# A change to a kernel

A Trainium2 kernel in raw Bass. Each change is traced through the code before it is run; then its result is given, and at the end why.

## The inputs

From the reference program:

~~~python
D_MODEL = 1024
BATCH = 1
SEQ = 256
DEPTH = 2
N_MIXERS = 4
ALPHA = (2 * DEPTH) ** 0.25
BETA = (8 * DEPTH) ** -0.25
LN_EPS = 1e-5
ML_HEADS = 4
ML_DV = D_MODEL // ML_HEADS
ML_DK = ML_DV // 2
ML_CHUNK = 64
ML_IN = 2 * ML_HEADS * ML_DK + 2 * D_MODEL + 4 * ML_HEADS
GLA_HEADS = 4
GLA_DK = D_MODEL // 2 // GLA_HEADS
GLA_DV = D_MODEL // GLA_HEADS
GLA_RANK = 16
GLA_TAU = 16.0
GLA_CHUNK = 32
GLA_IN = 2 * GLA_HEADS * GLA_DK + 2 * D_MODEL + 2 * GLA_RANK
LRU_WIDTH = D_MODEL
LRU_BLOCKS = 4
LRU_BW = LRU_WIDTH // LRU_BLOCKS
CONV_WIDTH = 4
LRU_C = 8.0
LRU_IN = 2 * LRU_WIDTH
MLA_HEADS = 8
MLA_NOPE = 128
MLA_ROPE = 64
MLA_DV = 128
MLA_Q_RANK = 384
MLA_KV_RANK = 256
MLA_IN = MLA_Q_RANK + MLA_KV_RANK + MLA_ROPE
ROPE_THETA = 10000.0
Q_BLOCK = 128
N_EXPERTS = 16
EXPERT_FF = 1024
CAPACITY_FACTOR = 2
N_MLSTM = (DEPTH - 0 + N_MIXERS - 1) // N_MIXERS
N_GLA = (DEPTH - 1 + N_MIXERS - 1) // N_MIXERS
N_LRU = (DEPTH - 2 + N_MIXERS - 1) // N_MIXERS
HEAD_DIM = 64
def setup_inputs(seed=0):
    out = dict(first_inputs(seed))
    for name, value in second_inputs(seed + 1).items():
        if name != "x":
            out[name + "_2"] = value
    return out
def setup_inputs(seed=0):
    import zlib
    import numpy as np
    out = dict(_drawn_inputs(seed))
    spreads = {}
    factors = {'mlstm_norm_g': 8.0,
     'gla_gate_b': 5.971,
     'gla_norm_g': 8.0,
     'pool_scale_2': 8.0,
     'subln_g_2': 8.0}
    for name, (base, spread) in spreads.items():
        noise = np.random.default_rng([zlib.crc32(name.encode()), seed]).standard_normal(out[name].shape)
        drawn = base * np.exp(spread * noise) if base else spread * noise
        out[name] = __import__('jax').numpy.asarray(drawn.astype(out[name].dtype))
    for name, factor in factors.items():
        out[name] = (out[name] * factor).astype(out[name].dtype)
    return out
~~~

## The kernel

This version passes the check below. Parts that the changes do not touch are left out, as marked.

~~~python
import math
from contextlib import ExitStack
import numpy as np
import concourse.bass as bass
import concourse.mybir as mybir
from concourse.alu_op_type import AluOpType as ALU
ACT = mybir.ActivationFunctionType
AX = mybir.AxisListType
F32 = mybir.dt.float32
F32R = mybir.dt.float32r
U32 = mybir.dt.uint32
U8 = mybir.dt.uint8
P = 128
SEQ, D = 256, 1024
NT = SEQ // P
KD = D // P
# ... lines 17 to 19 left out
HALF = 512
HEADS = 4
# ... lines 22 to 24 left out
NE, FF, CAP = 16, 1024, 32
GROUP = 4
NGROUP = NE // GROUP
SLOTS_E = GROUP * CAP
WINDOWS = (2, 4, 8, 16)
A_HEADS, HD = 8, 64
V_DIM = 2 * HD
# ... lines 32 to 37 left out
MOE_RING = 16
# ... lines 39 to 74 left out
    def __init__(self, n, slot, landed, lag, n_step=0, landed_step=0):
        self.n, self.slot, self.landed, self.lag = n, slot, landed, lag
# ... lines 77 to 86 left out
        self.last = [slot - RING for slot in range(MOE_RING)]
# ... lines 88 to 91 left out
        self.last[s] = self.n
# ... lines 93 to 113 left out
def program(nc, a, out, upto=8):
    ctx = ExitStack()
    with ctx:
        def sb(name, cols, dt=F32):
            return ctx.enter_context(nc.sbuf_tensor(name, [P, cols], dt))
        def sem(name):
            return ctx.enter_context(nc.semaphore(name))
# ... lines 121 to 139 left out
        stats = sb("stats", 64)
        mv = sb("mv", 16)
        std, rstd, nmr = sb("std", 8), sb("rstd", 8), sb("nmr", 8)
        small = sb("small", 128)
# ... lines 144 to 153 left out
        eye16 = cst[0:NE, C_EYE:C_EYE + NE * CAP]
        eps = cst[:, C_EPS:C_EPS + 1]
        x3, y3 = (t[:, :].rearrange("p (i d) -> p i d", i=NT) for t in (x_tok, y))
# ... lines 157 to 160 left out
        ps = [ctx.enter_context(nc.psum_tensor(f"bank{b}", [P, HALF], F32)) for b in range(8)]
# ... lines 162 to 165 left out
        def slot(u, k):
            return slots[u.slot].rearrange("p (k n) -> p k n", k=k)
# ... lines 168 to 171 left out
        moe_u[0] = st.loop(NGROUP, [1] * MOE_UNITS, MOE_RING)
        gla_u = st.units(16)
        moe_u[1] = st.loop(NGROUP, [1] * MOE_UNITS, MOE_RING)
        pool_u = st.unit()
        def ffn_units():
            return st.units(2), st.loop(5, [1, 1, 1, 0] * 2), st.unit()
        ffn_u = [ffn_units(), None]
        att_u = st.units(16)
        ffn_u[1] = ffn_units()
        slot_landed = [sem(f"slot{s}_landed") for s in range(MOE_RING)]
# ... lines 182 to 188 stand in the diff
        rel_out, rel_in = sem("rel_out"), sem("rel_in")
        var_ready, std_ready, rstd_ready = sem("var_ready"), sem("std_ready"), sem("rstd_ready")
        xhat_act, xhat_vec = sem("xhat_act"), sem("xhat_vec")
        xT_psum, xT_act, xT_vec = sem("xT_psum"), sem("xT_act"), sem("xT_vec")
# ... lines 193 to 198 left out
            def link(ins):
                count[0] += 1
                ins.then_inc(s, 1)
                eng.wait_ge(s, count[0])
            return link
        RESIDUALS = (0, 2, 4, 5, 6, 7)
        def ln_vector(dve, link, n, half=None, tile1=None):
            def add(i, c):
                cc = slice(c * HALF, (c + 1) * HALF)
                return nc.vector.scalar_tensor_tensor(y3[:, i, cc], x3[:, i, cc], ALPHA, ps[4 + 2 * c + i][:, :],
                                                      ALU.mult, ALU.add)
            def statistics(i, c):
                return nc.vector.bn_stats(stats[:, i * 12 + c * 6:i * 12 + c * 6 + 6], y3[:, i, c * HALF:(c + 1) * HALF])
            def inverse_std(i):
                dve.wait_ge(std_ready, NT * n + i + 1)
                link(nc.vector.reciprocal(rstd[:, i:i + 1], std[:, i:i + 1]))
                nc.vector.scalar_tensor_tensor(nmr[:, i:i + 1], mv[:, 2 * i:2 * i + 1], -1.0, rstd[:, i:i + 1],
                                               ALU.mult, ALU.mult).then_inc(rstd_ready, 1)
            if n:
                dve.wait_ge(x_ready, NT * n)
            rest = (0, 1)
            if half:
                rest = (1,)
                dve.wait_ge(*half)
                for i in range(NT):
                    ins = add(i, 0)
                link(ins)
                for i in range(NT):
                    statistics(i, 0)
            for i in range(NT):
                if tile1:
                    if i == 0:
                        dve.wait_ge(tile0_done, RESIDUALS.index(n) + 1)
                    else:
                        dve.wait_ge(*tile1)
                    for c in rest:
                        ins = add(i, c)
# ... lines 236 to 244 stand in the diff
            nc.vector.tensor_scalar(y3[:, 1, :], y3[:, 1, :], rstd[:, 1:2], nmr[:, 1:2],
                                    ALU.mult, ALU.add).then_inc(xhat_vec, 1)
        def ln_scalar(act, n):
            for i in range(NT):
# ... lines 249 to 251 left out
                if i == 0:
                    act.wait_ge(rstd_ready, NT * n + 1)
                    nc.scalar.activation(y3[:, 0, :], y3[:, 0, :], ACT.Identity, bias=nmr[:, 0:1],
                                         scale=rstd[:, 0:1]).then_inc(xhat_act, 1)
        def ln_gpsimd(pool, link, n, g_row, b_row):
# ... lines 257 to 262 left out
            for i in range(NT):
                pool.wait_ge((xhat_act, xhat_vec)[i], n + 1)
                nc.gpsimd.tensor_tensor(x3[:, i, :], y3[:, i, :], gb[:, 0:D], ALU.mult).then_inc(y_free, 1)
                pool.wait_ge(y_free, NT * n + i + 1)
                nc.gpsimd.tensor_tensor(x3[:, i, :], x3[:, i, :], gb[:, D:2 * D], ALU.add).then_inc(x_ready, 1)
        T_INDEX = (0, 1, 2, 3, None, 4, 5, 6)
        SPLIT = (0, 2, 5, 6, 7)
        def transpose_x(pe, gen):
# ... lines 271 to 280 stand in the diff
                    if i and k % 2:
                        last.then_inc(xT_psum, 1)
        def xT_scalar(act, gen):
            for k in range(KD) if gen in SPLIT else (0, 1, 4, 5):
                act.wait_ge(xT_psum, KD // 2 * T_INDEX[gen] + k // 2 + 1)
                src = ps[k // 2][:, k % 2 * SEQ:(k % 2 + 1) * SEQ]
                if gen:
                    g, b = ln_col(gen - 1)
                    nc.scalar.activation(xT3[:, k, :], src, ACT.Identity, bias=ln_cols[:, b + k:b + k + 1],
                                         scale=ln_cols[:, g + k:g + k + 1]).then_inc(xT_act, 1)
                else:
                    nc.scalar.activation(xT3[:, k, :], src, ACT.Copy).then_inc(xT_act, 1)
        def xT_vector(dve, gen):
            if gen in SPLIT:
                split_T(dve, "x", gen, xT3, xT_act, xT_acts(gen) - KD)
                return
            for k in (2, 3, 6, 7):
                dve.wait_ge(xT_psum, KD // 2 * T_INDEX[gen] + k // 2 + 1)
                src = ps[k // 2][:, k % 2 * SEQ:(k % 2 + 1) * SEQ]
                if gen:
                    g, b = ln_col(gen - 1)
                    nc.vector.tensor_scalar(xT3[:, k, :], src, ln_cols[:, g + k:g + k + 1],
                                            ln_cols[:, b + k:b + k + 1], ALU.mult, ALU.add).then_inc(xT_vec, 1)
                else:
                    nc.vector.tensor_copy(xT3[:, k, :], src).then_inc(xT_vec, 1)
# ... lines 306 to 308 left out
        def split_T(dve, kind, m, src, ready, before):
            n = split_before(kind, m)
            for b in range(4):
                c = slice(2 * b, 2 * b + 2)
                dve.wait_ge(ready, before + 2 * b + 2)
                nc.vector.tensor_copy(xT_hi3[:, c, :], src[:, c, :]).then_inc(xhi_vec, 1)
                dve.wait_ge(xhi_vec, n + b + 1)
                nc.vector.tensor_tensor(xT_lo3[:, c, :], src[:, c, :], xT_hi3[:, c, :].bitcast(F32),
                                        ALU.subtract).then_inc(xlo_ready, 1)
        def xT_acts(gen):
            return sum((KD if g in SPLIT else KD // 2) for g in range(gen + 1) if T_INDEX[g] is not None)
        def xT_vecs(gen):
            return sum(0 if g in SPLIT else KD // 2 for g in range(gen + 1) if T_INDEX[g] is not None)
        def wait_xT(eng, gen):
            eng.wait_ge(xT_act, xT_acts(gen))
            eng.wait_ge(xT_vec, xT_vecs(gen))
# ... lines 325 to 336 left out
        def token_major(pe, us, i, bank):
            for n, u in enumerate(us):
                pe.wait_ge(slot_landed[u.slot], u.landed)
# ... lines 340 to 344 left out
            if i == NT - 1:
                last.then_inc(unit_done, 2)
        def mixer_sync(sp, us, w_in, w_out, n_feature):
            n = 0
            for src, blocks in ((w_in, 6), (w_out, 2)):
                src = src.rearrange("(k p) n -> p k n", p=P)
                for b in range(blocks):
                    for half in range(2):
                        u = us[n]
                        wait_free(sp, u)
                        if n < 2 * n_feature:
                            part = src[:, :, b * HALF + half * 256:b * HALF + (half + 1) * 256]
                        else:
                            part = src[:, half * KD // 2:(half + 1) * KD // 2, b * HALF:(b + 1) * HALF]
                        sp.dma_start(slot(u, part.shape[1]), part).then_inc(slot_landed[u.slot], 16)
                        n += 1
        def wait_free(sp, u):
            if u.free_at() > 0:
                sp.wait_ge(unit_done, u.free_at())
# ... lines 364 to 385 left out
        def split_hi(act, u, g, raw, buf, at, first=False):
            act.wait_ge(slot_landed[u.slot], u.landed_at(g))
# ... lines 388 to 390 left out
            nc.scalar.activation(dst, raw, ACT.Copy).then_inc(hi_ready, 1)
# ... lines 392 to 395 left out
        class Mixer:
# ... lines 397 to 404 left out
            def done(self, c):
# ... lines 406 to 412 left out
            def products(self, pe, c, todo, operand):
                pe.wait_ge(split_ready, self.at + c + 1)
                for n, (dst, cols, act_at, start, stop, weights_first) in enumerate(todo):
                    if operand and (start or act_at[1] % 2 == 0):
                        pe.wait_ge(xlo_ready, split_before(*operand) + act_at[1] // 2 + 1)
                    for p, (wp, xp) in enumerate(PARTS):
# ... lines 419 to 421 left out
                        if c % 2 and n == 0 and p == 0:
                            last.then_inc(unit_done, 1 + (self.frees if c == self.count - 1 else 0))
# ... lines 424 to 462 left out
        neglam, lam_e, sub_g = small[:, 54:55], small[:, 56:58], small[:, 58:59]
# ... lines 464 to 466 left out
        def ml_tensor(pe):
            wait_xT(pe, 0)
            pe.wait_ge(gate_in, 32)
            for kk in range(KD):
                for t in range(2):
                    for d in range(2):
                        g = 2 * t + d
                        last = nc.tensor.matmul(ps[4][32 * g:32 * g + 4, 0:SEQ],
                                                gate_w[:, kk * 16 + d * 8 + t * 4:kk * 16 + d * 8 + t * 4 + 4],
                                                xT3[:, kk, :], start=(kk == 0), stop=(kk == KD - 1),
                                                tile_position=(0, 32 * g))
# ... lines 478 to 547 left out
        def ml_scalar(act):
# ... lines 549 to 554 left out
            for b in range(2):
                hi(act, 2 * b + 4)
                act.wait_ge(chunk_done, ml_mix.done(2 * b + 1))
# ... lines 558 to 560 left out
            for b in range(2):
                act.wait_ge(chunk_done, ml_mix.done(2 * b + 5))
                nc.scalar.activation(ml_qkT[:, 1024 + b * HALF:1024 + (b + 1) * HALF], ps[2 + b][:, :],
                                     ACT.Copy).then_inc(k_ready, 1)
# ... lines 565 to 572 left out
            def values(u):
                act.wait_ge(chunk_done, ml_mix.done(11 + 4 * u))
                for i in range(NT):
                    nc.scalar.activation(ml_v[:, i, u * HALF:(u + 1) * HALF], ps[i][:, :],
                                         ACT.Copy).then_inc(v_ready, 1)
# ... lines 578 to 590 left out
            for u in range(2):
                hi(act, *range(20 + 4 * u, 22 + 4 * u), *((22, 23) if u == 0 else ()))
                act.wait_ge(chunk_done, ml_mix.done(19 + 4 * u))
                for i in range(NT):
                    nc.scalar.activation(ml_o[:, i, u * HALF:(u + 1) * HALF], ps[(2 if u == 0 else 0) + i][:, :],
                                         ACT.Sigmoid).then_inc(o_ready, 1)
            act.wait_ge(den_ready, 1)
            def backward_part(i, h):
                act.wait_ge(num_psum, 4 * i + h + 1)
                if i == 1:
                    act.wait_ge(h_done, h + 1)
                nc.scalar.activation(ml_t[:, h, :], ps[AV_BANK[i, h]][:, DV:2 * DV], ACT.Copy,
                                     scale=den_c[:, i, h, 1:2]).then_inc(bpart_ready, 1)
            for h in range(HEADS):
                backward_part(0, h)
# ... lines 606 to 614 stand in the diff
        def head_std(act, m, i):
            act.wait_ge(hstat_ready, NT * m + i + 1)
            nc.scalar.activation(std[:, 4 * i:4 * i + 4], mv[:, 8 * i:8 * i + 8].rearrange("p (h s) -> p h s", s=2)[:, :, 1],
                                 ACT.Sqrt, bias=eps).then_inc(hstd_ready, 1)
        def head_scale(act, m, h):
            act.wait_ge(hrstd_ready, NT * m + 1)
            ins = nc.scalar.activation(y3[:, 0, h * DV:(h + 1) * DV], y3[:, 0, h * DV:(h + 1) * DV], ACT.Copy,
                                       scale=rstd[:, h:h + 1])
            if h == HEADS - 1:
                ins.then_inc(z_ready, 1)
        def head_stats(i):
            for h in range(HEADS):
                ins = nc.vector.bn_aggr(mv[:, 8 * i + 2 * h:8 * i + 2 * h + 2], stats[:, i * 24 + h * 6:i * 24 + h * 6 + 6])
            ins.then_inc(hstat_ready, 1)
        def head_center(i, h, src, gate):
            return nc.vector.scalar_tensor_tensor(y3[:, i, h * DV:(h + 1) * DV], src, mv[:, 8 * i + 2 * h:8 * i + 2 * h + 1],
                                                  gate[:, i, h * DV:(h + 1) * DV], ALU.subtract, ALU.mult)
# ... lines 632 to 634 left out
        def head_scale_vector(dve, m):
            dve.wait_ge(hrstd_ready, NT * m + 2)
            for h in range(HEADS):
                ins = nc.vector.tensor_scalar(y3[:, 1, h * DV:(h + 1) * DV], y3[:, 1, h * DV:(h + 1) * DV],
                                              rstd[:, 4 + h:5 + h], None, ALU.mult)
            ins.then_inc(z_ready, 1)
        def ml_vector(dve, link):
# ... lines 642 to 645 left out
            for t, r in enumerate((r_i, r_f)):
                for d in range(2):
                    g = 2 * t + d
                    ins = nc.vector.tensor_scalar(r[:, d, :], ps[4][32 * g:32 * g + 4, 0:SEQ],
                                                  gate_b[0:4, 2 * d + t:2 * d + t + 1], None, ALU.add)
                    ins.then_inc(gates_in, 1)
            dve.wait_ge(gates_in, 4)
            nc.vector.scalar_tensor_tensor(r_e, r_f, -1.0, r_f, ALU.mult, ALU.min).then_inc(gate_rows, 1)
# ... lines 654 to 668 left out
            nc.vector.tensor_scalar(r_M, r_M, -1.0, None, ALU.mult).then_inc(gate_rows, 1)
# ... lines 670 to 704 left out
            nc.vector.tensor_reduce(lam_e, lp[:, :, 0, :], AX.X, ALU.add).then_inc(lam_ready, 1)
# ... lines 706 to 722 left out
            def head(i, h):
                dve.wait_ge(bpart_ready, 4 * i + h + 1)
                nc.vector.scalar_tensor_tensor(y3[:, i, h * DV:(h + 1) * DV], ps[AV_BANK[i, h]][:, 0:DV],
                                               den_c[:, i, h, 0:1], ml_t[:, h, :], ALU.mult, ALU.add).then_inc(h_done, 1)
# ... lines 727 to 744 left out
            for h in range(HEADS):
# ... lines 746 to 758 left out
        def ml_sync(sp):
            mixer_sync(sp, ml_u, a["mlstm_w_in"][0], a["mlstm_w_out"][0], 2)
        ar = Arena()
        xin = ar(KD * SLOTS_E).rearrange("p (k c) -> p k c", k=KD)
        silu = ar(2 * HALF).rearrange("p (b n) -> p b n", b=2)
        hmid = ar(2 * HALF).rearrange("p (b n) -> p b n", b=2)
        hT = ar(2 * HALF).rearrange("p (b c) -> p b c", b=2)
        e_out = ar(D)
        idx_bc, gate_bc = ar(NE * CAP), ar(NE * CAP)
# ... lines 768 to 775 left out
        top_v, top_f = ar(CAP)[0:NE, :], ar(CAP)[0:NE, :]
        top_i = ar(CAP).bitcast(U32)[0:NE, :]
        bd_i, bd_hi, bd_lo = h_hi[0:NE, 0:HALF], h_hi[0:NE, HALF:2 * HALF], h_lo[0:NE, 0:HALF]
        ones_r, v_hi, v_lo = h_lo[0:NE, HALF:HALF + P], h_lo[0:NE, 640:640 + CAP], h_lo[0:NE, 672:672 + CAP]
        nmax, esum, ersum = small[:, 48:50], small[:, 50:52], small[:, 52:54]
        lg_psum, lmax_ready, lexp_ready, aff_ready, affT_psum = (sem(s) for s in ("lg_psum", "lmax_ready", "lexp_ready",
                                                                                  "aff_ready", "affT_psum"))
# ... lines 783 to 788 stand in the diff
        eout_act, eout_vec, scattered, y_added = (sem(s) for s in ("eout_act", "eout_vec", "scattered", "y_added"))
        B_GU, B_HT, B_DN, B_GA, B_PT = (0, 1), 2, (3, 4), (5, 6), 7
# ... lines 791 to 803 stand in the diff
                last = nc.tensor.transpose(ps[B_GU[0]][0:NE, i * P:(i + 1) * P], aff[:, i, :], ident)
                if i == 0:
                    last.then_inc(unit_done, 1)
            last.then_inc(affT_psum, 1)
            pe.wait_ge(bd_ready, m + 1)
            nc.tensor.matmul(ps[B_GA[0]][:, :], ones_r, bd_i, start=True, stop=True).then_inc(bdc_psum, 1)
            pe.wait_ge(bdg_ready, m + 1)
            nc.tensor.matmul(ps[B_GA[1]][:, :], ones_r, bd_hi, start=True, stop=False)
# ... lines 812 to 821 stand in the diff
                                                start=(i == 0), stop=(i == NT - 1))
                    if k % 4 == 3:
                        last.then_inc(gathered, 1)
                pe.wait_ge(pickg_ready, g + (m * NGROUP + 1))
                for i in range(NT):
# ... lines 827 to 835 stand in the diff
                        for k2 in range(2):
                            k = 2 * part + k2
                            for c in range(4):
                                w = slot((ug, uu)[c // 2], 2)[:, k2, (c % 2) * HALF:(c % 2 + 1) * HALF]
                                last = nc.tensor.matmul(ps[B_GU[j % 2]][32 * c:32 * c + 32, :],
                                                        xin[:, k, j * CAP:(j + 1) * CAP], w, start=(k == 0),
                                                        stop=(k == KD - 1), tile_position=(0, 32 * c))
                        last.then_inc(unit_done, 2)
                def transpose_h(pair):
                    if pair:
                        pe.wait_ge(hT_ready, g * 2 + (m * 8 + pair))
                    pe.wait_ge(h_ready, g * 4 + (m * 16 + 2 * pair + 2))
                    for c in range(4):
                        last = nc.tensor.transpose(ps[B_HT][:, c * P:(c + 1) * P], hmid[:, pair, c * P:(c + 1) * P], ident)
                    last.then_inc(hT_psum, 1)
                gate_up(0)
                gate_up(1)
                pe.wait_ge(h_ready, g * 4 + (m * 16 + 1))
                gate_up(2)
                transpose_h(0)
# ... lines 856 to 875 stand in the diff
                for i in range(NT):
                    for c in range(2):
                        nc.tensor.matmul(ps[SC_BANK[i][c]][:, :], pick_gT[:, i * P:(i + 1) * P],
                                         e_out[:, c * HALF:(c + 1) * HALF], start=True, stop=True).then_inc(scattered, 1)
                pe.wait_ge(y_added, g * 4 + (m * 16 + 4))
        def moe_scalar(act, m):
            act.wait_ge(lmax_ready, m + 1)
            for i in range(NT):
                ins = nc.scalar.activation(aff[:, i, :], ps[B_PT][:, i * NE:(i + 1) * NE], ACT.Exp, bias=nmax[:, i:i + 1],
                                           accum_out=esum[:, i:i + 1])
# ... lines 886 to 891 stand in the diff
                nc.scalar.activation(xin[:, 0:4, :], ps[B_GA[0]][:, :].rearrange("p (k c) -> p k c", k=4),
                                     ACT.Copy).then_inc(xin_act, 1)
                act.wait_ge(pickT_psum, g + (m * NGROUP + 1))
                nc.scalar.activation(pick_gT, ps[B_PT][:, 0:SEQ], ACT.Copy).then_inc(pickT_ready, 1)
                for j in range(GROUP):
                    act.wait_ge(unit_done, us[8 * j + 7].done_at(g))
                    nc.scalar.activation(silu[64:128, j % 2, :], ps[B_GU[j % 2]][0:64, :], ACT.Silu).then_inc(silu_ready, 1)
                act.wait_ge(unit_done, us[MOE_UNITS - 1].done_at(g))
                nc.scalar.activation(e_out[:, 0:HALF], ps[B_DN[0]][:, :], ACT.Copy).then_inc(eout_act, 1)
        def moe_vector(dve, link, m):
# ... lines 902 to 906 left out
            for i in range(NT):
                ins = nc.vector.tensor_scalar(aff[:, i, :], aff[:, i, :], ersum[:, i:i + 1], None, ALU.mult)
# ... lines 909 to 911 left out
            for r in range(CAP // 8):
                c, src, dst = slice(8 * r, 8 * r + 8), affT[r % 2], affT[1 - r % 2]
                link(nc.vector.max(top_v[:, c], src))
                ins = nc.vector.max_index(top_i[:, c], top_v[:, c], src)
                if r < CAP // 8 - 1:
                    ins = nc.vector.match_replace(dst, top_v[:, c], src, -1.0)
# ... lines 918 to 920 left out
            def block_rows(dst, src):
                return nc.vector.tensor_tensor(dst.rearrange("p (e c) -> p e c", e=NE), eye3,
                                               src[:, None, :].broadcast_to([NE, NE, CAP]), ALU.mult)
            nc.vector.tensor_copy(ones_r, ones[0:NE, 0:P])
            block_rows(bd_i, top_f).then_inc(bd_ready, 1)
            link(nc.vector.tensor_copy(v_hi, top_v))
# ... lines 927 to 935 stand in the diff
            def hT_copy(g, j):
                if j % 2 == 0:
                    dve.wait_ge(hT_psum, g * 2 + (m * 8 + j // 2 + 1))
                    nc.vector.tensor_copy(hT[:, j // 2, :], ps[B_HT][:, :]).then_inc(hT_ready, 1)
            with dve.Fori(0, NGROUP) as g:
                cols = bass.ts(g, SLOTS_E)
                for i in range(NT):
                    ins = nc.vector.tensor_scalar(pick[:, i, :], idx_bc[:, cols], cst[:, C_TOK + i:C_TOK + i + 1], None,
# ... lines 944 to 949 stand in the diff
                dve.wait_ge(gathered, g * 2 + (m * NGROUP * 2 + 2))
                nc.vector.tensor_copy(xin[:, 4:8, :], ps[B_GA[1]][:, :].rearrange("p (k c) -> p k c", k=4)).then_inc(xin_vec, 1)
                for j in range(GROUP):
                    dve.wait_ge(silu_ready, g * 4 + (m * 16 + j + 1))
                    nc.vector.tensor_tensor(hmid[64 * (j % 2):64 * (j % 2) + 64, j // 2, :], silu[64:128, j % 2, :],
                                            ps[B_GU[j % 2]][64:128, :], ALU.mult).then_inc(h_ready, 1)
# ... lines 956 to 958 left out
                dve.wait_ge(unit_done, us[MOE_UNITS - 1].done_at(g))
                nc.vector.tensor_copy(e_out[:, HALF:D], ps[B_DN[1]][:, :]).then_inc(eout_vec, 1)
                for i in range(NT):
                    for c in range(2):
                        dve.wait_ge(scattered, g * 4 + (m * 16 + 2 * i + c + 1))
# ... lines 964 to 970 stand in the diff
            for i in range(NT):
                nc.gpsimd.tensor_scalar(y3[:, i, :], x3[:, i, :], ALPHA, None, ALU.mult).then_inc(y_init, 1)
        def moe_sync(sp, m):
            us = moe_u[m]
            def wait_slot(u, g):
                sp.wait_ge(unit_done, u.free_at(g))
                if u.slot >= RING:
                    sp.wait_ge(chunk_done, chunk0[("ml", "gla")[m]] + (MIX_CHUNKS, 16)[m])
            with sp.Fori(0, NGROUP) as g:
                for j in range(GROUP):
                    for part in range(4):
                        for n, name in enumerate(("moe_w_gate", "moe_w_up")):
                            u = us[8 * j + 2 * part + n]
# ... lines 984 to 995 stand in the diff
        gl_zT = gl_qkT.rearrange("p (k t) -> p k t", k=KD)
        gl_v = ar(NT * D).rearrange("p (i d) -> p i d", i=NT)
        gl_r = ar(NT * D).rearrange("p (i d) -> p i d", i=NT)
        gl_z = ar(2 * 1024)
# ... lines 1000 to 1075 left out
        def gla_scalar(act):
            hi = gla_mix.hi
            act.wait_ge(glr_psum, 1)
            nc.scalar.activation(glrT.rearrange("p d t -> p (d t)"), ps[7][0:RANK, :], ACT.Copy).then_inc(glr_ready, 1)
            hi(act, 2, 3)
            for b in range(2):
                hi(act, 4 + b)
                act.wait_ge(chunk_done, gla_mix.done(2 * b + 1))
# ... lines 1084 to 1090 left out
            for b in range(2):
                act.wait_ge(chunk_done, gla_mix.done(2 * b + 5))
                nc.scalar.activation(gl_k[:, b * HALF:(b + 1) * HALF], ps[2 + b][:, :], ACT.Copy).then_inc(gk_ready, 1)
            for n in range(len(LEVELS)):
# ... lines 1095 to 1098 left out
                if n % 2:
                    m = n // 2
                    act.wait_ge(unit_done, gla_u[5 + 2 * m].done_at())
                    for i in range(NT):
                        src = ps[2 + 2 * m % 6 + i][:, :]
                        if m < 2:
                            nc.scalar.activation(gl_v[:, i, m * HALF:(m + 1) * HALF], src, ACT.Copy).then_inc(gv_ready, 1)
                        else:
                            nc.scalar.activation(gl_r[:, i, (m - 2) * HALF:(m - 1) * HALF], src, ACT.Silu).then_inc(gr_ready, 1)
# ... lines 1108 to 1115 left out
        def gla_vector(dve, link):
# ... lines 1117 to 1119 left out
            for d in range(2):
                lo(dve, 4 + d)
                for h in range(4):
                    nc.vector.tensor_scalar(gl_z[:, d * 1024 + h * SEQ:d * 1024 + (h + 1) * SEQ],
                                            ps[4 + d * 2 + h // 2][:, (h % 2) * SEQ:(h % 2 + 1) * SEQ],
                                            mix_cols[:, 25 + d * 4 + h:26 + d * 4 + h], None, ALU.add).then_inc(ga_in, 1)
            dve.wait_ge(ga_in, 8)
            nc.vector.scalar_tensor_tensor(gl_l, gl_z, -1.0, gl_z, ALU.mult, ALU.min).then_inc(ga_rows, 1)
# ... lines 1128 to 1131 left out
            for d in range(2):
                for h in range(4):
                    c = slice(h * SEQ, (h + 1) * SEQ)
                    src, dst = gl_z[:, d * 1024:(d + 1) * 1024][:, c], gl_B[:, d, c]
                    if d:
                        src, dst = src[:, ::-1], dst[:, ::-1]
# ... lines 1138 to 1152 left out
            def q_side(n):
                dve.wait_ge(e_exp, 2 * n + 2)
                dve.wait_ge(gq_ready, 2)
                nc.vector.tensor_tensor(gl_E[:, n % 2, 1, :], gl_E[:, n % 2, 1, :], gl_q, ALU.mult).then_inc(qd_ready, 1)
# ... lines 1157 to 1171 left out
            for i in range(NT):
                nc.vector.tensor_scalar(gl_A[:, i, :, i * P:(i + 1) * P], ps[i][:, :].rearrange("p (h t) -> p h t", h=4),
                                        2.0, None, ALU.mult).then_inc(diag_ready, 1)
# ... lines 1175 to 1198 left out
        def gla_gpsimd(pool):
            pool.wait_ge(gk_ready, 2)
            for n in range(len(LEVELS)):
                pool.wait_ge(e_exp, 2 * n + 1)
                nc.gpsimd.tensor_tensor(gl_E[:, n % 2, 0, :], gl_E[:, n % 2, 0, :], gl_k, ALU.mult).then_inc(kd_ready, 1)
# ... lines 1204 to 1211 left out
        def pool_tensor(pe, gen):
# ... lines 1213 to 1238 left out
            last.then_inc(unit_done, 1)
# ... lines 1240 to 1245 left out
        def pool_vector(dve, link):
# ... lines 1247 to 1249 left out
            dve.wait_ge(slot_landed[u.slot], u.landed)
            dve.wait_ge(scale_in, 16)
            scale4 = scale_bc.rearrange("p (g n) -> p g n", g=4)[:, :, None, :].broadcast_to([P, 4, 2, 256])
            nc.vector.tensor_tensor(w, w, scale4, ALU.mult).then_inc(scaled_ready, 1)
            for k in (2, 3, 6, 7):
                dve.wait_ge(d_psum, k // 2 + 1)
                nc.vector.tensor_scalar(dT[:, k, :], ps[k // 2][:, k % 2 * SEQ:(k % 2 + 1) * SEQ],
                                        ln_cols[:, g + k:g + k + 1], None, ALU.mult).then_inc(d_vec, 1)
        def pool_gpsimd(pool, link, gen):
            pool.wait_ge(y_added, 32)
# ... lines 1260 to 1263 left out
        def pool_sync(sp):
            u = pool_u
            wait_free(sp, u)
            sp.dma_start(slots[u.slot].rearrange("p (g k n) -> p g k n", g=4, k=2),
                         a["pool_w_2"][0].rearrange("g (k p) n -> p g k n", p=P)).then_inc(slot_landed[u.slot], 16)
            sp.wait_ge(y_added, 32)
            sp.dma_start(band.rearrange("p s g t -> p (s g t)"), a["band"]).then_inc(band_in, 16)
            sp.dma_start(scale_bc, a["pool_scale_2"].broadcast_to([P, D])).then_inc(scale_in, 16)
# ... lines 1272 to 1280 left out
        def ffn_tensor(pe, m, gen):
# ... lines 1282 to 1285 left out
            def gate_up(s, at, first=False):
                for f in range(2):
                    for n in range(2):
                        buf = n
                        pe.wait_ge(split_ready, at + (2 * f + n + 1))
                        for k in range(KD):
                            if first and f == n == 0 and k % 2 == 0:
                                pe.wait_ge(xlo_ready, split_before("x", gen) + k // 2 + 1)
                            for p, (wp, xp) in enumerate(PARTS):
# ... lines 1295 to 1298 left out
                                if f == 1 and k == 0 and p == 0:
                                    last.then_inc(unit_done, 1)
                        last.then_inc(chunk_done, 1)
            def down(s, at, units, base, end=False):
                for f in range(2):
                    pe.wait_ge(split_ready, at + (f + 1))
                    pe.wait_ge(fh_ready, base + (f + 1))
                    for i in range(NT):
                        for c in range(2):
                            for p, (wp, hp) in enumerate(PARTS):
# ... lines 1309 to 1311 left out
                                if f == 1 and i == 0 and c == 0 and p == 0:
                                    last.then_inc(unit_done, units)
# ... lines 1314 to 1324 left out
        def ffn_scalar(act, m):
# ... lines 1326 to 1331 left out
            def silu(s, f, done):
                b = 2 * s + f
                act.wait_ge(chunk_done, done)
# ... lines 1335 to 1350 left out
        def ffn_vector(dve, link, m, gen):
# ... lines 1352 to 1357 left out
            def hidden(s, f, blocks):
                b = 2 * s + f
                dve.wait_ge(fsilu_ready, blocks + 1)
                nc.vector.tensor_tensor(f_silu[:, b, :], f_silu[:, b, :], ps[b][:, SEQ:2 * SEQ], ALU.mult).then_inc(fprod_ready, 1)
# ... lines 1362 to 1386 left out
        def ffn_sync(sp, m):
# ... lines 1388 to 1390 left out
            def load(u, g, src):
                sp.wait_ge(unit_done, u.free_at(g))
                sp.dma_start(slot(u, src.shape[1]), src).then_inc(slot_landed[u.slot], 16)
# ... lines 1394 to 1408 left out
        at_e = ar(2 * 2 * 384).rearrange("p (b c n) -> p b c n", b=2, c=2)
        at_a = ar(2 * 384).rearrange("p (b n) -> p b n", b=2)
        at_aT = ar(2 * 384).rearrange("p (b n) -> p b n", b=2)
        KEYS = (slice(0, P), slice(P, 3 * P))
        at_max = small[:, 64:72].rearrange("p (b c i) -> p b c i", b=2, c=2)
        at_sum = small[:, 72:80].rearrange("p (b c i) -> p b c i", b=2, c=2)
        at_rec = small[:, 80:88].rearrange("p (b c i) -> p b c i", b=2, c=2)
# ... lines 1416 to 1418 left out
        as_psum, amax_ready, aexp_ready, arec_ready, alam_ready, aw_ready, aT_psum, aT_ready, ao_psum, ao_vec, ao_act = (
# ... lines 1420 to 1423 left out
        def att_tensor(pe, gen):
# ... lines 1425 to 1440 left out
            def values(h):
                pe.wait_ge(aT_ready, h + 1)
                if h >= 2:
                    pe.wait_ge(ao_vec, h - 1)
# ... lines 1445 to 1468 left out
        def att_scalar(act, gen):
            for b in range(4):
                att_mix.hi(act, 2 * b + 2, 2 * b + 3)
                act.wait_ge(chunk_done, att_mix.done(2 * b + 1))
                nc.scalar.activation(at_q[:, 2 * b:2 * b + 2, :],
                                     ps[b][:, :].rearrange("p (h t) -> p h t", h=2), ACT.Copy).then_inc(aq_ready, 1)
            att_mix.hi(act, *range(10, 22))
            def v_half(m):
                act.wait_ge(chunk_done, att_mix.done(19 + 4 * m))
                nc.scalar.activation(at_v[:, 0, m * HALF:(m + 1) * HALF], ps[2 * m][:, :], ACT.Copy).then_inc(av_act, 1)
            def squares(h):
                act.wait_ge(ao_vec, h + 1)
# ... lines 1481 to 1486 left out
            def exps(h):
                act.wait_ge(amax_ready, h + 1)
                b = h % 2
                for c in range(2):
                    for i in range(NT):
                        ins = nc.scalar.activation(at_e[:, b, c, KEYS[i]], at_e[:, b, c, KEYS[i]], ACT.Exp,
                                                   bias=at_max[:, b, c, i:i + 1], accum_out=at_sum[:, b, c, i:i + 1])
# ... lines 1494 to 1501 left out
            for h in range(A_HEADS):
                act.wait_ge(aT_psum, h + 1)
                nc.scalar.activation(at_aT[:, h % 2, :], ps[h % 2][:, 0:384], ACT.Copy).then_inc(aT_ready, 1)
# ... lines 1505 to 1510 left out
            nc.scalar.activation(o_std, at_ss, ACT.Sqrt, bias=eps, scale=1.0 / V_DIM).then_inc(ostd_ready, 1)
            zT_scalar(act, 2, at_zT, lambda k: sub_g)
            att_mix.hi(act, *range(26, 32))
        def att_vector(dve, link, gen):
            att_mix.lo(dve, *range(2, 10))
            for b in range(4):
                att_mix.lo(dve, 2 * b + 10, 2 * b + 11)
                dve.wait_ge(chunk_done, att_mix.done(2 * b + 9))
# ... lines 1519 to 1522 left out
            def v_half(m):
                dve.wait_ge(chunk_done, att_mix.done(19 + 4 * m))
                nc.vector.tensor_copy(at_v[:, 1, m * HALF:(m + 1) * HALF], ps[2 * m + 1][:, :]).then_inc(av_vec, 1)
            def logits(h):
# ... lines 1527 to 1530 left out
                for c in range(2):
                    ins = nc.vector.scalar_tensor_tensor(at_e[:, b, c, :], ps[4 + 2 * b + c][:, 0:384], HD ** -0.5,
                                                         at_bias[:, h, :], ALU.mult, ALU.add)
                link(ins)
                for i in range(NT):
                    ins = nc.vector.tensor_reduce(at_max[:, b, :, i], at_e[:, b, :, KEYS[i]], AX.X, ALU.max, negate=True)
# ... lines 1537 to 1557 stand in the diff
            att_mix.lo(dve, 22)
            logits(1)
            att_mix.lo(dve, 23)
            combine(0)
            v_half(1)
# ... lines 1563 to 1573 left out
            dve.wait_ge(ao_vec, A_HEADS)
            for i in range(NT):
                v = y3[:, i, :].rearrange("p (h d) -> p h d", h=A_HEADS)
                nc.vector.tensor_tensor(v, v, o_std[:, 8 * i:8 * i + 8].unsqueeze(2).broadcast_to([P, A_HEADS, V_DIM]),
                                        ALU.mult).then_inc(z_ready, 1)
            zT_vector(dve, 2, at_zT)
            att_mix.lo(dve, *range(26, 32))
        def att_sync(sp):
            mixer_sync(sp, att_u, a["w_qkv_2"][0], a["w_o_2"][0], 4)
        small_sq = f_silu
        MISC = 16 * 7
        PAR = 16 * 11
        n_w = 2 * QK + 2 * D
# ... lines 1587 to 1593 stand in the diff
                         allow_slow_non_contiguous=True).then_inc(gate_in, 16)
        def setup_scalar(act):
            act.dma_start(cst[:, C_EYE:], a["consts"][:, C_EYE:]).then_inc(const_in, 16)
        def setup_gpsimd(pool):
            at = 0
# ... lines 1599 to 1617 left out
        def setup_vector(dve):
            nc.vector.memset(ones[:, :], 1.0)
            nc.vector.memset(rel_t[BUCKETS:BUCKETS + 1, :], MASKED).then_inc(const_ready, 1)
            dve.wait_ge(const_in, 16)
# ... lines 1622 to 1628 left out
        def _(sp):
            setup_sync(sp)
            parts = [lambda: ml_sync(sp), lambda: moe_sync(sp, 0), lambda: gla_sync(sp), lambda: moe_sync(sp, 1),
                     lambda: pool_sync(sp), lambda: ffn_sync(sp, 0), lambda: att_sync(sp), lambda: ffn_sync(sp, 1)]
            for n in range(upto):
                parts[n]()
            sp.wait_ge(x_ready, NT * upto)
            sp.dma_start(out.rearrange("o (i p) d -> p (o i) d", p=P), x3).then_inc(x_out, 16)
            sp.wait_ge(x_out, 16)
# ... lines 1638 to 1712 left out
~~~

## The check

Each version is built for the chip and then run in the instruction-level simulator with its race detector on. The run must end, and the outputs must be finite and agree with the reference within bounds. A version can fail by a data race, a semaphore race, a deadlock, NaN or inf, wrong values, a read of memory that it has not written, or a refusal by the build. The simulator fills memory that was never written with NaN and refuses most reads of bytes that still belong to an earlier tile. The race detector takes semaphore waits and drains, with what follows from them, as order. Queue order serves between TensorE's matmuls and transposes, except in the row-tile case below; on another engine it does not order a compute instruction's write after an earlier compute instruction's read, whatever the distance. It also counts as data races, when nothing orders them, two engines on one PSUM bank and 32-partition quadrant, reads included; two matmuls from different row tiles of one tiling mode into one bank and quadrant; and two Pool instructions in which different Q7 cores both read or both write the same 16 partitions, the cores being counted from each operand's start partition. A wait on an engine's compute instruction covers its earlier compute instructions. Most reads of SBUF or PSUM bytes last written under another tensor's name are refused, padding included.

## Change 1, to the kernel above

~~~diff
--- before.py
+++ after.py
@@ -182,7 +182,7 @@
         unit_done = sem("unit_done")
         hi_ready, split_ready, chunk_done = sem("hi_ready"), sem("split_ready"), sem("chunk_done")
         xhi_vec, xlo_ready = sem("xhi_vec"), sem("xlo_ready")
-        x_in, ident_in, const_in = sem("x_in"), sem("ident_in"), sem("const_in")
+        x_in, ident_in, const_in = [sem(f"x{i}_in") for i in range(NT)], sem("ident_in"), sem("const_in")
         gate_in, par_in, misc_in = sem("gate_in"), sem("par_in"), sem("misc_in")
         act_chain, vec_chain, pool_chain = sem("act_chain"), sem("vec_chain"), sem("pool_chain")
         const_ready = sem("const_ready")
@@ -236,9 +236,10 @@
                     link(ins)
                 if i:
                     inverse_std(0)
-                for c in rest:
-                    ins = statistics(i, c)
-                link(ins)
+                if tile1:
+                    for c in rest:
+                        ins = statistics(i, c)
+                    link(ins)
                 nc.vector.bn_aggr(mv[:, 2 * i:2 * i + 2], stats[:, i * 12:i * 12 + 12]).then_inc(var_ready, 1)
             inverse_std(1)
             dve.wait_ge(rstd_ready, NT * n + NT)
@@ -271,10 +272,11 @@
             src = y3 if gen else x3
             if not gen:
                 pe.wait_ge(ident_in, 16)
-                pe.wait_ge(x_in, 16 * NT)
             for i in range(NT):
                 if gen:
                     pe.wait_ge((xhat_act, xhat_vec)[i], gen)
+                else:
+                    pe.wait_ge(x_in[i], 16)
                 for k in range(KD):
                     last = nc.tensor.transpose(ps[k // 2][:, (k % 2) * SEQ + i * P:(k % 2) * SEQ + (i + 1) * P],
                                                src[:, i, k * P:(k + 1) * P], ident)
@@ -606,9 +608,8 @@
             head_std(act, 0, 0)
             for h in range(HEADS):
                 backward_part(1, h)
-                if h >= 2:
-                    for hh in range(2):
-                        head_scale(act, 0, 2 * h - 4 + hh)
+            for h in range(HEADS):
+                head_scale(act, 0, h)
             head_std(act, 0, 1)
             zT_scalar(act, 0, ml_zT, lambda k: mix_cols[:, k:k + 1])
             hi(act, *range(26, 32))
@@ -783,6 +784,7 @@
         bdg_ready, bdg_psum = sem("bdg_ready"), sem("bdg_psum")
         bd_ready, bdc_psum, idxbc_ready, gatebc_ready = (sem(s) for s in ("bd_ready", "bdc_psum", "idxbc_ready",
                                                                          "gatebc_ready"))
+        y_stats = sem("y_stats")
         y_init, pick_ready, pickg_ready, gathered = (sem(s) for s in ("y_init", "pick_ready", "pickg_ready", "gathered"))
         xin_act, xin_vec, pickT_psum, pickT_ready = (sem(s) for s in ("xin_act", "xin_vec", "pickT_psum", "pickT_ready"))
         silu_ready, h_ready, hT_psum, hT_ready = (sem(s) for s in ("silu_ready", "h_ready", "hT_psum", "hT_ready"))
@@ -791,13 +793,14 @@
         SC_BANK = ((5, 6), (3, 4))
         def moe_tensor(pe, m, gen):
             us = moe_u[m]
-            wait_xT(pe, gen)
             pe.wait_ge(misc_in, MISC)
-            for i in range(NT):
-                for k in range(KD):
+            for k in range(KD):
+                done, before = ((xT_act, xT_acts(gen)), (xT_vec, xT_vecs(gen)))[k // 2 % 2]
+                pe.wait_ge(done, before - KD // 2 + k // 4 * 2 + k % 2 + 1)
+                for i in range(NT):
                     last = nc.tensor.matmul(ps[B_PT][:, i * NE:(i + 1) * NE], xT3[:, k, i * P:(i + 1) * P],
                                             rout_w[:, (m * KD + k) * NE:(m * KD + k + 1) * NE],
-                                            start=(k == 0), stop=(k == KD - 1))
+                                            start=(k == i == 0), stop=(k == KD - 1 and i == NT - 1))
             last.then_inc(lg_psum, 1)
             pe.wait_ge(aff_ready, m + 1)
             for i in range(NT):
@@ -812,10 +815,11 @@
             nc.tensor.matmul(ps[B_GA[1]][:, :], ones_r, bd_lo, start=False, stop=True).then_inc(bdg_psum, 1)
             pe.wait_ge(x_ready, NT * gen)
             pe.wait_ge(idxbc_ready, m + 1)
-            pe.wait_ge(gatebc_ready, m + 1)
             with pe.Fori(0, NGROUP) as g:
                 pe.wait_ge(pick_ready, g + (m * NGROUP + 1))
                 for k in range(KD):
+                    if k == 4:
+                        pe.wait_ge(gatebc_ready, m + 1)
                     for i in range(NT):
                         last = nc.tensor.matmul(ps[B_GA[k // 4]][:, (k % 4) * P:(k % 4 + 1) * P],
                                                 x3[:, i, k * P:(k + 1) * P], pick[:, i, :],
@@ -827,9 +831,10 @@
                     last = nc.tensor.transpose(ps[B_PT][:, i * P:(i + 1) * P], pick_g[:, i, :], ident)
                 last.then_inc(pickT_psum, 1)
                 pe.wait_ge(xin_act, g + (m * NGROUP + 1))
-                pe.wait_ge(xin_vec, g + (m * NGROUP + 1))
                 def gate_up(j):
                     for part in range(4):
+                        if j == 0 and part == 2:
+                            pe.wait_ge(xin_vec, g + (m * NGROUP + 1))
                         ug, uu = us[8 * j + 2 * part], us[8 * j + 2 * part + 1]
                         pe.wait_ge(slot_landed[ug.slot], ug.landed_at(g))
                         pe.wait_ge(slot_landed[uu.slot], uu.landed_at(g))
@@ -856,20 +861,18 @@
                 gate_up(3)
                 transpose_h(1)
                 pe.wait_ge(hT_ready, g * 2 + (m * 8 + 2))
-                for part in range(4):
-                    ud = us[32 + 4 * part:36 + 4 * part]
+                for f in range(KD):
+                    ud = us[32 + 2 * f:34 + 2 * f]
                     for u in ud:
                         pe.wait_ge(slot_landed[u.slot], u.landed_at(g))
-                    for f2 in range(2):
-                        half, f = part // 2, 2 * (part % 2) + f2
-                        for c in range(2):
-                            for j in range(GROUP):
-                                last = nc.tensor.matmul(ps[B_DN[c]][32 * j:32 * j + 32, :],
-                                                        hT[:, j // 2, f * P + (j % 2) * 64 + half * 32:f * P + (j % 2) * 64 + half * 32 + 32],
-                                                        slot(ud[j], 2)[:, f2, c * HALF:(c + 1) * HALF],
-                                                        start=(half == 0 and f == 0), stop=(half == 1 and f == 3),
-                                                        tile_position=(0, 32 * j))
-                    last.then_inc(unit_done, 4)
+                    half, fh = f // 4, f % 4
+                    for c in range(2):
+                        for j in range(GROUP):
+                            at = fh * P + (j % 2) * 64 + half * 32
+                            last = nc.tensor.matmul(ps[B_DN[c]][32 * j:32 * j + 32, :], hT[:, j // 2, at:at + CAP],
+                                                    slot(ud[j // 2], 2)[:, j % 2, c * HALF:(c + 1) * HALF],
+                                                    start=(f == 0), stop=(f == KD - 1), tile_position=(0, 32 * j))
+                    last.then_inc(unit_done, 2)
                 pe.wait_ge(pickT_ready, g + (m * NGROUP + 1))
                 pe.wait_ge(eout_act, g + (m * NGROUP + 1))
                 pe.wait_ge(eout_vec, g + (m * NGROUP + 1))
@@ -886,6 +889,8 @@
             ins.then_inc(lexp_ready, 1)
             act.wait_ge(bdc_psum, m + 1)
             nc.scalar.activation(idx_bc, ps[B_GA[0]][:, :], ACT.Copy).then_inc(idxbc_ready, 1)
+            act.wait_ge(bdg_psum, m + 1)
+            nc.scalar.activation(gate_bc, ps[B_GA[1]][:, :], ACT.Copy).then_inc(gatebc_ready, 1)
             us = moe_u[m]
             with act.Fori(0, NGROUP) as g:
                 act.wait_ge(gathered, g * 2 + (m * NGROUP * 2 + 1))
@@ -927,9 +932,6 @@
             link(nc.vector.tensor_tensor(v_lo, top_v, v_hi.bitcast(F32), ALU.subtract))
             block_rows(bd_hi, v_hi.bitcast(F32))
             block_rows(bd_lo, v_lo.bitcast(F32)).then_inc(bdg_ready, 1)
-            dve.wait_ge(bdg_psum, m + 1)
-            nc.vector.tensor_copy(gate_bc, ps[B_GA[1]][:, :]).then_inc(gatebc_ready, 1)
-            dve.wait_ge(gatebc_ready, m + 1)
             dve.wait_ge(idxbc_ready, m + 1)
             dve.wait_ge(y_init, NT * (m + 1))
             us = moe_u[m]
@@ -944,6 +946,7 @@
                                                   ALU.is_equal)
                 ins.then_inc(pick_ready, 1)
                 dve.wait_ge(pick_ready, g + (m * NGROUP + 1))
+                dve.wait_ge(gatebc_ready, m + 1)
                 for i in range(NT):
                     ins = nc.vector.tensor_tensor(pick_g[:, i, :], pick[:, i, :], gate_bc[:, cols], ALU.mult)
                 ins.then_inc(pickg_ready, 1)
@@ -964,7 +967,9 @@
                         cc = slice(c * HALF, (c + 1) * HALF)
                         nc.vector.tensor_tensor(y3[:, i, cc], y3[:, i, cc], ps[SC_BANK[i][c]][:, :],
                                                 ALU.add).then_inc(y_added, 1)
-            dve.wait_ge(y_added, 16 * (m + 1))
+                        dve.wait_ge(y_added, g * 4 + (m * 16 + 2 * i + c + 1))
+                        nc.vector.bn_stats(stats[:, i * 12 + c * 6:i * 12 + c * 6 + 6], y3[:, i, cc]).then_inc(y_stats, 1)
+                dve.wait_ge(y_stats, g * 4 + (m * 16 + 4))
         def moe_gpsimd(pool, m, gen):
             pool.wait_ge(x_ready, NT * gen)
             pool.wait_ge(xT_psum, KD // 2 * (T_INDEX[gen] + 1))
@@ -984,12 +989,12 @@
                             wait_slot(u, g)
                             src = a[name][m, g * GROUP + j].rearrange("(k p) f -> p k f", p=P)
                             sp.dma_start(slot(u, 2), src[:, 2 * part:2 * part + 2, :]).then_inc(slot_landed[u.slot], 16)
-                for part in range(4):
-                    for j in range(GROUP):
-                        u = us[32 + 4 * part + j]
+                for f in range(KD):
+                    for pair in range(2):
+                        u = us[32 + 2 * f + pair]
                         wait_slot(u, g)
-                        src = a["moe_w_down"][m, g * GROUP + j].rearrange("(f p) d -> p f d", p=P)
-                        sp.dma_start(slot(u, 2), src[:, 2 * part:2 * part + 2, :]).then_inc(slot_landed[u.slot], 16)
+                        src = a["moe_w_down"][m, bass.ds(g * GROUP + 2 * pair, 2), f * P:(f + 1) * P, :]
+                        sp.dma_start(slot(u, 2), src.rearrange("e p d -> p e d")).then_inc(slot_landed[u.slot], 16)
         ar = Arena()
         gl_qkT = ar(2 * 4 * SEQ)
         gl_q, gl_k = gl_qkT[:, 0:1024], gl_qkT[:, 1024:2048]
@@ -1537,21 +1542,22 @@
                 ins.then_inc(amax_ready, 1)
             def combine(h):
                 dve.wait_ge(aexp_ready, h + 1)
+                if h >= 2:
+                    dve.wait_ge(ao_vec, h - 1)
                 b = h % 2
                 link(nc.vector.reciprocal(at_rec[:, b], at_sum[:, b]))
-                link(nc.vector.tensor_scalar(at_rec[:, b, 1, :], at_rec[:, b, 1, :], neglam, None, ALU.mult))
-                for i in range(NT):
-                    ins = nc.vector.tensor_scalar(at_e[:, b, 1, KEYS[i]], at_e[:, b, 1, KEYS[i]], at_rec[:, b, 1, i:i + 1],
-                                                  None, ALU.mult)
-                link(ins)
-                for i in range(NT):
-                    ins = nc.vector.scalar_tensor_tensor(at_a[:, b, KEYS[i]], at_e[:, b, 0, KEYS[i]], at_rec[:, b, 0, i:i + 1],
-                                                         at_e[:, b, 1, KEYS[i]], ALU.mult, ALU.add)
+                link(nc.vector.scalar_tensor_tensor(at_rec[:, b, 1, :], at_rec[:, b, 1, :], neglam, at_sum[:, b, 0, :],
+                                                    ALU.mult, ALU.mult))
+                for i in range(NT):
+                    ins = nc.vector.scalar_tensor_tensor(at_a[:, b, KEYS[i]], at_e[:, b, 1, KEYS[i]], at_rec[:, b, 1, i:i + 1],
+                                                         at_e[:, b, 0, KEYS[i]], ALU.mult, ALU.add)
                 ins.then_inc(aw_ready, 1)
             def outputs(h):
                 dve.wait_ge(ao_psum, h + 1)
-                nc.vector.tensor_copy(y3[:, :, h * V_DIM:(h + 1) * V_DIM],
-                                      ps[2 + h % 2][:, 0:2 * P].rearrange("p (i d) -> p i d", i=NT)).then_inc(ao_vec, 1)
+                for i in range(NT):
+                    ins = nc.vector.tensor_scalar(y3[:, i, h * V_DIM:(h + 1) * V_DIM], ps[2 + h % 2][:, i * P:(i + 1) * P],
+                                                  at_rec[:, h % 2, 0, i:i + 1], None, ALU.mult)
+                ins.then_inc(ao_vec, 1)
             dve.wait_ge(x_ready, NT * gen)
             v_half(0)
             logits(0)
@@ -1587,7 +1593,7 @@
         def setup_sync(sp):
             sp.dma_start(ident, a["consts"][:, C_ID:C_ID + P]).then_inc(ident_in, 16)
             for i in range(NT):
-                sp.dma_start(x3[:, i, :], a["x"][0, i * P:(i + 1) * P, :]).then_inc(x_in, 16)
+                sp.dma_start(x3[:, i, :], a["x"][0, i * P:(i + 1) * P, :]).then_inc(x_in[i], 16)
             sp.dma_start(gate_w[:, :].rearrange("p (k n) -> p k n", k=KD),
                          a["mlstm_w_in"][0][:, n_w:n_w + 16].rearrange("(k p) n -> p k n", p=P)).then_inc(gate_in, 16)
             sp.dma_start(gate_b[0:4, :], a["mlstm_gate_b"].rearrange("o d t h -> h (o d t)"),
~~~

### Trace

**1. Hunks in order.**
- Semaphores: `x_in` becomes two semaphores, one per tile.
- `ln_vector`: `statistics` and its `link` now run only with `tile1`; touches `stats`, `mv`.
- `transpose_x`: gen 0 waits `x_in[i]` per tile.
- `ml_scalar`: the four `head_scale` calls follow all `backward_part(1, h)`.
- New semaphore `y_stats`.
- Router matmuls: k outermost, per-k waits, one `start` and one `stop` in bank 7.
- `gatebc_ready` wait moves to k == 4 of the gather, bank 6.
- `xin_vec` wait moves to `gate_up(0)`, part 2.
- Down projection: units 32..47 re-paired; banks 3, 4; `unit_done` by 2.
- The `gate_bc` copy moves from VectorE to ScalarE; VectorE waits for it inside the loop.
- `bn_stats` enters the MoE add loop.
- `moe_sync`: matching weight loads with `bass.ds`.
- Attention `combine` and `outputs`: normalisation deferred; touches `at_rec`, `at_sum`, `y3`.
- `setup_sync`: DMA i increments `x_in[i]`.

**2. x_in.** Each semaphore gets one DMA of 16, and PE waits 16 on the one for tile i before reading `x3[:, i]`. Could ScalarE copy half-filled banks? `xT_psum` is incremented only `if i and k % 2`, after both tiles' transposes. `ln_vector(0)` has no x wait of its own; its operands come through PE work that follows both waits. Closed as far as printed; any other user of `x_in` is in left-out lines.

**3. ML head scaling.** Before, h = 2 scaled heads 0, 1 and h = 3 scaled heads 2, 3. Now h = 0..3 run in a row after `backward_part(1, 3)`. The last call (h = 3) still increments `z_ready`. ScalarE reaches `bpart_ready` 8 without waiting for `hrstd_ready`, so it waits for less before serving VectorE. `head_std(act, 0, 1)` remains after the scales. No new cycle.

**4. Router.** The MoE gens are 1 and 3, neither in `SPLIT`, so each engine adds 4. ScalarE produces k = 0, 1, 4, 5 and VectorE k = 2, 3, 6, 7. `k // 2 % 2` gives 0, 0, 1, 1, 0, 0, 1, 1, the right engine. The count `k // 4 * 2 + k % 2 + 1` gives 1, 2 for k = 0, 1, then 1, 2 for 2, 3, then 3, 4 and 3, 4. At k = 5 and k = 7 both engines' full counts are reached, so the removed `wait_xT` is recovered before the banks are reused.

Do two interleaved groups in bank 7 clear each other? `start=(k == i == 0)` is true once. The Trainium skill's PSUM page says `first_mm` clears the bits of the whole bank on the quadrants written, and a later matmul without it overwrites where the bit is clear. The (k=0, i=1) matmul, on disjoint columns 16..31 over all 128 partitions, therefore overwrites; later ones add. The old form would fail with k outermost; the new one uses the allowed idiom. `lg_psum` rides on the last matmul. Bank 7's earlier reader, the residual add of `ps[7]`, precedes `xhat_vec`, which the transposes await.

**5. gate_bc on ScalarE.** ScalarE waits `bdg_psum` m+1, reads bank 6, writes `gate_bc`. PE makes `bdg_psum` after `bdg_ready` from VectorE, so VectorE's earlier reads of those bytes, including the previous layer's, are covered. No cycle: `bdg_ready` needs only VectorE's top-k work.

Bank 6: the gather for k = 4..7 writes it after `gatebc_ready`. k = 0..3 write bank 5, whose ScalarE reader increments `idxbc_ready`, still awaited. ScalarE on bank 6 with PE on bank 5 is no conflict. VectorE reads `gate_bc` after its own `gatebc_ready` wait, so `pick_g` is ordered. The constant m+1 in the loop is satisfied on every later trip.

**6. xin_vec.** `k = 2 * part + k2`, so parts 0, 1 read `xin[:, 0:4]`, written by ScalarE under `xin_act`; part 2 begins at k = 4. Does `gate_up(0)` now overwrite bank 0 while VectorE reads it? On trip g ≥ 1, PE waited for all four `h_ready` of the previous trip in `transpose_h(1)`. On g = 0 the reader of the affinity transposes precedes `bd_ready`. `gate_up(1)` follows the `xin_vec` wait in PE order. Closed.

**7. Down projection.** Loads: f = 0 gives units 32, 33; f = 3 gives 38, 39; f = 7 gives 46, 47. Unit 32+2f+pair holds experts g·4+2·pair and +1, rows f·128..f·128+127, as `[128, 2, 1024]`, filling `slot(u, 2)`. PE for j takes `ud[j // 2]` and `j % 2`, the same expert.

Rows: `hmid` row is 64·(j%2) + 32·half + token, column n of that half; the transpose puts it at `hT[:, j // 2, fh*128 + row]`. The ff index is half·512 + fh·128 + p = f·128 + p with half = f//4, fh = f%4. For f = 5, j = 3: `at` = 128+64+32 = 224, pair 1, rows 640..767. Right.

Flags: start at f = 0 for each (c, j), each j in its own quadrant, stop at f = 7. All four share row tile 0, so no row-tile clash in a bank. Releases: 8·2 = 16, as 4·4 was; with 32 for gate/up, 48 per trip. Releases keep unit order and each trip of f needs only two loads, so 16 slots cannot starve it. The source is a permutation with a contiguous last dimension of 1024, destination partitions in dim 0, which is legal for the DMA.

**8. MoE statistics.** After each add, VectorE waits `y_added` g·4 + m·16 + 2i + c + 1: at m=0, g=0 these are 1..4; at g=3, 13..16; at m=1, g=3, 29..32. The increments match. `bn_stats` reads 512 columns, the width `statistics` already uses. The next trip writes `y3` and `stats` again; `y_stats` g·4 + m·16 + 4 is awaited at the end of each trip, so reads and writes are complete. The last trip leaves statistics of the final `y3`.

Is `bn_aggr` ordered after them? The last wait is `y_stats` 16 (or 32), before `ln_vector`. The non-`tile1` path performs no add, so it is the MoE path: n = 1, 3 are absent from `RESIDUALS`. Does the first `bn_stats` overwrite `stats` under the previous norm's `bn_aggr`? That norm waited `std_ready`, which follows `var_ready`. The call arguments themselves are left out.

**9. Attention algebra.** Old: e0/s0 + e1·neglam/s1. New `at_a` = e0 + e1·(neglam·s0/s1), then `outputs` multiplies by 1/s0: equal. `at_rec[:, b, 0, i]` is per query partition; the output bank has queries on partitions and `i*P` columns for tile i, with V_DIM = 128 = P. The second operation reads the reciprocal after a `link`, and its own `link` precedes the pointer-scalar use. Exponentials are taken after max subtraction, so finite ranges hold.

**10. at_rec lifetime.** `combine(h)` rewrites buffer h%2, which `outputs(h-2)` reads. The wait `ao_vec` ≥ h-1 is exactly outputs 0..h-2 done: combine(2) needs 1, combine(7) needs 6. `ao_vec` still rises once per head, on the second instruction, so it covers both. `at_sum` is read by two linked instructions before `aw_ready`; ScalarE rewrites it only after `logits(h+2)`, which must follow `combine(h)` because `at_e` has two buffers. Could the new wait deadlock? Only if `outputs(h-2)` stands after `combine(h)` in VectorE order; that loop is in left-out lines. The printed order shows logits one head ahead of combine, and PE's `values(h)` likewise waits `ao_vec` h-1.
Legality: `outputs` has one PSUM tensor input and an SBUF pointer scalar, output fp32 in SBUF; fine.

**11. Weighing.** Every printed count, bank and index closes. The unseen parts include the attention head loop, other users of `x_in`, the `ln_vector` call arguments, and the total of semaphores after two are added. The riskiest new access is the `at_rec` read in `outputs`, closed by `dve.wait_ge(ao_vec, h - 1)`; next is the shared bank 7, closed by `start=(k == i == 0)`. The forecast is a pass.

Verdict before the run: it passes the check (chance of passing: 84 in 100).

### Result

The version passed the check.

## Why change 1 passed

A near version failed with a data race:

~~~text
RaceCondition: Single-core race (core 0)
WRITE(small) without proper synchronization with prior op READ(small) which is DVE instruction #790, but this WRITE is only synchronized with DVE instructions through #787.
Prior Instruction I-6813 : DVE TensorScalarPtr wait:S[ao_psum]>=1 out=[dt.float32@y_set:[[2048, 128], [1, 128]]] in=[dt.float32@bank2_set:[[512, 128], [1, 128]], dt.float32@small_set+80:[[128, 128], [1, 1]]] op0=AluOpType.mult reverse0=False op1=AluOpType.bypass reverse1=False apply_transpose=False is_tensor_scalar_addr=False is_scalar_tensor_tensor=False is_tensor_tensor_scan=False negate_second_output=False 
[cut]
~~~

From that version to this one:

~~~diff
--- before.py
+++ after.py
@@ -1543,4 +1543,6 @@
             def combine(h):
                 dve.wait_ge(aexp_ready, h + 1)
+                if h >= 2:
+                    dve.wait_ge(ao_vec, h - 1)
                 b = h % 2
                 link(nc.vector.reciprocal(at_rec[:, b], at_sum[:, b]))
~~~

The riskiest place is the lifetime of `at_rec`. After the change, `outputs(h)` reads `at_rec[:, h % 2, 0, i:i + 1]` after PE has done the head's products. `combine(h + 2)` rewrites the same half with `link(nc.vector.reciprocal(at_rec[:, b], at_sum[:, b]))`. Both run on VectorE. By the check's rule, queue order there does not order a write after an earlier read. The line that orders them is `dve.wait_ge(ao_vec, h - 1)`. `outputs` increments `ao_vec` once per head, on its second instruction, so the value h - 1 covers heads 0 to h - 2.

The near version differs only in lacking that wait. Its message names the read: `wait:S[ao_psum]>=1`, `bank2_set`, `small_set+80`. Since `at_rec` is `small[:, 80:88]`, this is `outputs(0)`, tile 0, reading column 80. The message does not identify the writing instruction; it is likely the reciprocal of `combine(2)`, ordered only through DVE #787 while the read is #790.

The old `outputs` was a `tensor_copy` that never read `at_rec`, so that kernel needed no such wait. Elsewhere, the single `start=(k == i == 0)` in bank 7 follows the Trainium skill's PSUM idiom of one `first_mm` and disjoint columns. Whether the missing wait would harm a chip is not run.

The trace in hindsight. Step 10 decided it: it paired the read in `outputs(h-2)` with the rewrite in `combine(h)` and counted the wait, 1 for head 2 and 6 for head 7. Both recount correctly. Steps 2, 8 and 10 leaned on left-out lines: other users of `x_in`, the `ln_vector` call arguments, and the attention head loop. Step 10's closing of `at_sum` also rests on `logits(h+2)` following `combine(h)` in that loop. The pass settles these in the simulator, along with the semaphore total that step 11 left open.

To carry over. When a change defers a scaling so that a double-buffered scalar is read later, find the next rewrite of that buffer half, and check that a semaphore wait covers the late read even when both instructions are on VectorE.
